# Engine assignment for evacuating the final token-major output transposes

A Trainium2 kernel in raw Bass, reviewed for correctness before it was run.

## The reference

~~~python
import jax, jax.numpy as jnp
from jax import lax
import numpy as np
D_MODEL = 1024
BATCH = 1
SEQ = 512
DEPTH = 4
DEC_BATCH = 1
DEC_SEQ = 64
PAST_LEN = 256
CHUNK = 64
N_MIXERS = 3
N_SB = (DEPTH + 2) // 3
N_CONV = (DEPTH + 1) // 3
N_GLA = DEPTH // 3
SB_HEADS = 16
SB_HEAD_DIM = D_MODEL // SB_HEADS
SB_Q_BLOCK = 128
CONV_WIDTH = 3
GLA_HEADS = 4
GLA_KEY_DIM = D_MODEL // 2
GLA_VALUE_DIM = D_MODEL
GLA_DK = GLA_KEY_DIM // GLA_HEADS
GLA_DV = GLA_VALUE_DIM // GLA_HEADS
GLA_GATE_RANK = 16
GLA_GATE_NORMALIZER = 16.0
GLA_IN_DIM = 2 * GLA_KEY_DIM + 2 * GLA_VALUE_DIM + GLA_GATE_RANK
MLP_HIDDEN = 4 * D_MODEL
NORM_EPS = 1e-6
kernel_name = 'hybrid_stickbreak_shortconv_gla_stream_step'
def rms_norm(x, gain):
    xf = x.astype(jnp.float32)
    y = xf * lax.rsqrt(jnp.mean(xf * xf, axis=-1, keepdims=True) + NORM_EPS)
    return (y * gain.astype(jnp.float32)).astype(x.dtype)
def sq_relu_mlp(x, w_up, w_down):
    h = jax.nn.relu(x @ w_up)
    return (h * h) @ w_down
def stick_breaking_block(q, k, v, q_pos, k_pos):
    z = jnp.einsum('bqhd,bkhd->bhqk', q.astype(jnp.float32), k.astype(jnp.float32)) * (SB_HEAD_DIM ** -0.5)
    mask = k_pos[None, :] < q_pos[:, None]
    log_not = jnp.where(mask, jax.nn.log_sigmoid(-z), 0.0)
    rev = lax.cumsum(log_not, axis=3, reverse=True)
    tail = jnp.pad(rev[..., 1:], ((0, 0), (0, 0), (0, 0), (0, 1)))
    a = jnp.where(mask, jnp.exp(jax.nn.log_sigmoid(z) + tail), 0.0)
    return jnp.einsum('bhqk,bkhd->bqhd', a, v.astype(jnp.float32))
def sb_project(h, w_qkv):
    b, t, _ = h.shape
    qkv = (h @ w_qkv).reshape(b, t, 3, SB_HEADS, SB_HEAD_DIM)
    return qkv[:, :, 0], qkv[:, :, 1], qkv[:, :, 2]
def sb_mix_prompt(h, w_qkv, w_o):
    b, t, _ = h.shape
    q, k, v = sb_project(h, w_qkv)
    nb = t // SB_Q_BLOCK
    q_blocks = q.reshape(b, nb, SB_Q_BLOCK, SB_HEADS, SB_HEAD_DIM).transpose(1, 0, 2, 3, 4)
    pos = jnp.arange(t, dtype=jnp.int32)
    pos_blocks = pos.reshape(nb, SB_Q_BLOCK)
    o = lax.map(lambda qp: stick_breaking_block(qp[0], k, v, qp[1], pos), (q_blocks, pos_blocks))
    o = o.transpose(1, 0, 2, 3, 4).reshape(b, t, D_MODEL).astype(h.dtype)
    return o @ w_o, k, v
def sb_mix_sample(h, cache_k, cache_v, w_qkv, w_o):
    b, t, _ = h.shape
    q, k, v = sb_project(h, w_qkv)
    past = cache_k.shape[1]
    k_all = jnp.concatenate([cache_k.astype(k.dtype), k], axis=1)
    v_all = jnp.concatenate([cache_v.astype(v.dtype), v], axis=1)
    q_pos = past + jnp.arange(t, dtype=jnp.int32)
    k_pos = jnp.arange(past + t, dtype=jnp.int32)
    o = stick_breaking_block(q, k_all, v_all, q_pos, k_pos).reshape(b, t, D_MODEL).astype(h.dtype)
    return o @ w_o, k, v
def short_conv_mix(h, conv_prefix, w_in, w_conv, w_out):
    gate_b, gate_c, xp = jnp.split(h @ w_in, 3, axis=-1)
    u = gate_c * xp
    u_ext = jnp.concatenate([conv_prefix.astype(u.dtype), u], axis=1)
    t = h.shape[1]
    y = w_conv[0] * u_ext[:, 0:t]
    for i in range(1, CONV_WIDTH):
        y = y + w_conv[i] * u_ext[:, i:i + t]
    return (gate_b * y) @ w_out, u_ext[:, -(CONV_WIDTH - 1):]
def gla_project(h, w_in, w_gk2, b_gk):
    b, t, _ = h.shape
    splits = [GLA_KEY_DIM, 2 * GLA_KEY_DIM, 2 * GLA_KEY_DIM + GLA_VALUE_DIM, 2 * GLA_KEY_DIM + 2 * GLA_VALUE_DIM]
    q, k, v, g_out, gk_low = jnp.split(h @ w_in, splits, axis=-1)
    gk = jax.nn.log_sigmoid((gk_low @ w_gk2 + b_gk).astype(jnp.float32)) / GLA_GATE_NORMALIZER
    def heads(a, dh):
        return a.reshape(b, t, GLA_HEADS, dh).transpose(0, 2, 1, 3).astype(jnp.float32)
    return heads(q, GLA_DK) * (GLA_DK ** -0.5), heads(k, GLA_DK), heads(v, GLA_DV), heads(gk, GLA_DK), g_out
def gla_chunk(state, q, k, v, g):
    L = q.shape[2]
    b = jnp.cumsum(g, axis=2)
    o_inter = jnp.einsum('bhld,bhde->bhle', q * jnp.exp(b), state)
    mask = jnp.tril(jnp.ones((L, L), dtype=bool))
    diff = b[:, :, :, None, :] - b[:, :, None, :, :]
    decay = jnp.exp(jnp.where(mask[:, :, None], diff, -jnp.inf))
    a = jnp.einsum('bhtd,bhsd,bhtsd->bhts', q, k, decay)
    o_intra = jnp.einsum('bhts,bhse->bhte', a, v)
    b_last = b[:, :, -1, :]
    new_state = jnp.exp(b_last)[..., None] * state + jnp.einsum('bhld,bhle->bhde', k * jnp.exp(b_last[:, :, None, :] - b), v)
    return new_state, o_inter + o_intra
def gla_output(o, g_out, norm_w, w_o, dtype):
    bsz, _, t, _ = o.shape
    o = o * lax.rsqrt(jnp.mean(o * o, axis=-1, keepdims=True) + NORM_EPS) * norm_w.astype(jnp.float32)
    o = o.transpose(0, 2, 1, 3).reshape(bsz, t, GLA_VALUE_DIM).astype(dtype)
    return (o * jax.nn.silu(g_out)) @ w_o
def gla_mix_prompt(h, w_in, w_gk2, b_gk, norm_w, w_o):
    bsz, t, _ = h.shape
    q, k, v, g, g_out = gla_project(h, w_in, w_gk2, b_gk)
    nc = t // CHUNK
    def to_chunks(a):
        return a.reshape(bsz, GLA_HEADS, nc, CHUNK, a.shape[-1]).transpose(2, 0, 1, 3, 4)
    def step(state, blk):
        return gla_chunk(state, *blk)
    s0 = jnp.zeros((bsz, GLA_HEADS, GLA_DK, GLA_DV), jnp.float32)
    s_final, o = lax.scan(step, s0, (to_chunks(q), to_chunks(k), to_chunks(v), to_chunks(g)))
    o = o.transpose(1, 2, 0, 3, 4).reshape(bsz, GLA_HEADS, t, GLA_DV)
    return gla_output(o, g_out, norm_w, w_o, h.dtype), s_final.astype(h.dtype)
def gla_mix_sample(h, state, w_in, w_gk2, b_gk, norm_w, w_o):
    q, k, v, g, g_out = gla_project(h, w_in, w_gk2, b_gk)
    s_new, o = gla_chunk(state.astype(jnp.float32), q, k, v, g)
    return gla_output(o, g_out, norm_w, w_o, h.dtype), s_new.astype(h.dtype)
def setup_inputs(seed: int = 0) -> dict:
    key = jax.random.key(seed)
    ks = jax.random.split(key, 24)
    f32 = jnp.float32
    def nrm(k, shape, scale=1.0):
        return jax.random.normal(k, shape, f32) * scale
    def w(k, shape, fan_in):
        return jax.random.normal(k, shape, f32) * (fan_in ** -0.5)
    def gain(k, shape):
        return 1.0 + 0.1 * jax.random.normal(k, shape, f32)
    return {
        'x_prompt': nrm(ks[0], (BATCH, SEQ, D_MODEL)),
        'x_sample': nrm(ks[1], (DEC_BATCH, DEC_SEQ, D_MODEL)),
        'cache_sb_k': nrm(ks[2], (N_SB, DEC_BATCH, PAST_LEN, SB_HEADS, SB_HEAD_DIM)),
        'cache_sb_v': nrm(ks[3], (N_SB, DEC_BATCH, PAST_LEN, SB_HEADS, SB_HEAD_DIM)),
        'state_conv': nrm(ks[4], (N_CONV, DEC_BATCH, CONV_WIDTH - 1, D_MODEL)),
        'state_gla': nrm(ks[5], (N_GLA, DEC_BATCH, GLA_HEADS, GLA_DK, GLA_DV), 0.5),
        'norm_mix': gain(ks[6], (DEPTH, D_MODEL)),
        'norm_mlp': gain(ks[7], (DEPTH, D_MODEL)),
        'sb_w_qkv': w(ks[8], (N_SB, D_MODEL, 3 * D_MODEL), D_MODEL),
        'sb_w_o': w(ks[9], (N_SB, D_MODEL, D_MODEL), D_MODEL),
        'conv_w_in': w(ks[10], (N_CONV, D_MODEL, 3 * D_MODEL), D_MODEL),
        'conv_w': w(ks[11], (N_CONV, CONV_WIDTH, D_MODEL), CONV_WIDTH),
        'conv_w_out': w(ks[12], (N_CONV, D_MODEL, D_MODEL), D_MODEL),
        'gla_w_in': w(ks[13], (N_GLA, D_MODEL, GLA_IN_DIM), D_MODEL),
        'gla_w_gk2': w(ks[14], (N_GLA, GLA_GATE_RANK, GLA_KEY_DIM), GLA_GATE_RANK),
        'gla_b_gk': nrm(ks[15], (N_GLA, GLA_KEY_DIM), 0.1),
        'gla_norm': gain(ks[16], (N_GLA, GLA_DV)),
        'gla_w_o': w(ks[17], (N_GLA, GLA_VALUE_DIM, D_MODEL), GLA_VALUE_DIM),
        'mlp_w_up': w(ks[18], (DEPTH, D_MODEL, MLP_HIDDEN), D_MODEL),
        'mlp_w_down': w(ks[19], (DEPTH, MLP_HIDDEN, D_MODEL), MLP_HIDDEN),
        'norm_final': gain(ks[20], (D_MODEL,)),
    }
def reference(x_prompt, x_sample, cache_sb_k, cache_sb_v, state_conv, state_gla,
              norm_mix, norm_mlp, sb_w_qkv, sb_w_o, conv_w_in, conv_w, conv_w_out,
              gla_w_in, gla_w_gk2, gla_b_gk, gla_norm, gla_w_o, mlp_w_up, mlp_w_down, norm_final):
    hp, hs = x_prompt, x_sample
    sb_k_p, sb_v_p, sb_k_s, sb_v_s = [], [], [], []
    conv_p, conv_s, gla_p, gla_s = [], [], [], []
    for i in range(DEPTH):
        j = i // N_MIXERS
        a_p = rms_norm(hp, norm_mix[i])
        a_s = rms_norm(hs, norm_mix[i])
        if i % N_MIXERS == 0:
            o_p, k_p, v_p = sb_mix_prompt(a_p, sb_w_qkv[j], sb_w_o[j])
            o_s, k_s, v_s = sb_mix_sample(a_s, cache_sb_k[j], cache_sb_v[j], sb_w_qkv[j], sb_w_o[j])
            sb_k_p.append(k_p); sb_v_p.append(v_p); sb_k_s.append(k_s); sb_v_s.append(v_s)
        elif i % N_MIXERS == 1:
            zero_prefix = jnp.zeros((a_p.shape[0], CONV_WIDTH - 1, D_MODEL), a_p.dtype)
            o_p, c_p = short_conv_mix(a_p, zero_prefix, conv_w_in[j], conv_w[j], conv_w_out[j])
            o_s, c_s = short_conv_mix(a_s, state_conv[j], conv_w_in[j], conv_w[j], conv_w_out[j])
            conv_p.append(c_p); conv_s.append(c_s)
        else:
            o_p, g_p = gla_mix_prompt(a_p, gla_w_in[j], gla_w_gk2[j], gla_b_gk[j], gla_norm[j], gla_w_o[j])
            o_s, g_s = gla_mix_sample(a_s, state_gla[j], gla_w_in[j], gla_w_gk2[j], gla_b_gk[j], gla_norm[j], gla_w_o[j])
            gla_p.append(g_p); gla_s.append(g_s)
        hp = hp + o_p
        hs = hs + o_s
        hp = hp + sq_relu_mlp(rms_norm(hp, norm_mlp[i]), mlp_w_up[i], mlp_w_down[i])
        hs = hs + sq_relu_mlp(rms_norm(hs, norm_mlp[i]), mlp_w_up[i], mlp_w_down[i])
    y_prompt = rms_norm(hp, norm_final)
    y_sample = rms_norm(hs, norm_final)
    return (y_prompt, y_sample,
            jnp.stack(sb_k_p), jnp.stack(sb_v_p), jnp.stack(sb_k_s), jnp.stack(sb_v_s),
            jnp.stack(conv_p), jnp.stack(conv_s), jnp.stack(gla_p), jnp.stack(gla_s))
_drawn_inputs = setup_inputs
def setup_inputs(seed=0):
    import zlib
    import numpy as np
    out = dict(_drawn_inputs(seed))
    spreads = {}
    factors = {}
    for name, (base, spread) in spreads.items():
        noise = np.random.default_rng([zlib.crc32(name.encode()), seed]).standard_normal(out[name].shape)
        drawn = base * np.exp(spread * noise) if base else spread * noise
        out[name] = __import__('jax').numpy.asarray(drawn.astype(out[name].dtype))
    for name, factor in factors.items():
        out[name] = (out[name] * factor).astype(out[name].dtype)
    return out
~~~

## The kernel before

This version failed with a data race:

~~~text
PsumBankConflict: PSUM bank conflict (core 0): PE WRITE(bank1) and the earlier DVE READ(bank1) both use PSUM bank 1, partitions 0-31, and nothing orders them: the earlier instruction is DVE instruction #1579 and engine PE is only synchronized with DVE instructions through #1578. Two engines may not access one 2048-byte PSUM bank within the same 32-partition quadrant at the same time, reads included and whether or not their bytes overlap (here partitions 0-127 on DVE and 0-63 on PE): the bank is one single-ported RAM per partition and the hardware does not arbitrate. On trn2 the NEFF runs to completion and NRT reports TRAINIUM_NC_ERROR_TYPE_PSUM_COLLISION (NRT_EXEC_COMPLETED_WITH_ERR, code 1004), a colliding read can return corrupted data and a colliding Activation or DVE write is mostly dropped; measured for every pairing of a PE write, an Activation read or write and a DVE read or write in one block, clean across quadrants and across banks. Order the two with a semaphore wait, or put them on different banks. (neuron-cc's scheduler fences such pairs, in a pass concourse does not run; Tile serializes the accesses to each PSUM bank.)
[cut]
~~~

Parts that the change does not touch are left out, as marked.

~~~python
from contextlib import ExitStack
import concourse.bass as bass
from concourse import mybir
F32 = mybir.dt.float32
F32R = mybir.dt.float32r
BF16 = mybir.dt.bfloat16
U8 = mybir.dt.uint8
ALU = mybir.AluOpType
ACT = mybir.ActivationFunctionType
P = 128
EPS = 1e-6
CLAMP = 2.0 ** 62
MASKED = -1e30
TRI = 8.0
D = 1024
KC = D // P
TP = 512
TS = 64
T = TP + TS
HALF = T // 2
NT = 5
SLAB = 256
HEADS = 16
HD = 64
PAST = 256
IN_SLABS = 3 * D // SLAB
OUT_SLABS = D // SLAB
GROUPS = 4
LAYER_SLABS = IN_SLABS + OUT_SLABS + GROUPS * 2 * OUT_SLABS
SLABS = 4 * LAYER_SLABS
V_MIX, V_MLP, V_FIN, V_CONV, V_BG, V_GN, V_STATE, V_ROWS = 0, 32, 64, 72, 96, 100, 102, 118
ZC = [0, 512, 1024, 1472]
COLS = 1472
GH = 4
GDK, GDV = 128, 256
GT = GH * T
TB_X, TB_VEC, TB_SB0, TB_GV, TB_GK, TB_SB3, TB_Y, TB_END = 0, 9, 10, 34, 44, 49, 73, 83
LEVELS = [0, 32, 16, 8, 4, 2, 1, 64]
def first_slab(layer):
# ... lines 40 to 42 left out
def trunk(nc, x_prompt, x_sample, cache_sb_k, cache_sb_v, state_conv, state_gla, norm_mix, norm_mlp, sb_w_qkv, sb_w_o,
          conv_w_in, conv_w, conv_w_out, gla_w_in, gla_w_gk2, gla_b_gk, gla_norm, gla_w_o, mlp_w_up, mlp_w_down,
          norm_final, y_prompt, y_sample, sb_k_p, sb_v_p, sb_k_s, sb_v_s, conv_p, conv_s, gla_p, gla_s):
    with ExitStack() as ctx:
        def sb(name, shape, dt):
            return ctx.enter_context(nc.sbuf_tensor(name, shape, dt))
        def sem(name):
            return ctx.enter_context(nc.semaphore(name))
        def passing(name, shape, dt):
            with nc.sbuf_tensor(name, shape, dt) as t:
                return t
        X = sb("X", [P, KC, T], F32)
# ... lines 55 to 79 left out
        bank = [ctx.enter_context(nc.psum_tensor(f"bank{i}", [P, 512], F32)) for i in range(8)]
# ... lines 81 to 126 left out
        KT = stg[:, 0:5120].rearrange("p (t f) -> p t f", t=NT)
        CK = stg[:, 5120:7168].rearrange("p (j f) -> p j f", j=2)
        VT = mixs[:, 0:5120].rearrange("p (t f) -> p t f", t=NT)
        CV = mixs[:, 5120:7168].rearrange("p (j f) -> p j f", j=2)
        CKT = mixs[:, 7168:9216].rearrange("p (c k) -> p c k", c=KC)
# ... lines 132 to 136 left out
        U = mixs[:, 0:KC * 580].rearrange("p (c t) -> p c t", c=KC)
        Y = [mixs[:, 4640 + 580 * i:4640 + 580 * i + 578] for i in range(2)]
# ... lines 139 to 141 left out
        SS = mixs[:, 7424:8448].rearrange("p (h e) -> p h e", h=GH)
# ... lines 143 to 150 left out
        SP_ = stg[:, 2560:3584].rearrange("p (h e) -> p h e", h=GH)
        Q, K = flat(0, 4), flat(4, 8)
        QI, KD = flat(16 - 8, 16 - 4), flat(16 - 4, 16)
        O = big[:, 0:KC, :]
        SQ = big[:, 8:16, :]
        RG, rtmp = mixs[:, 0:GT], mixs[:, GT:2 * GT]
        RG3 = RG.rearrange("p (h t) -> p h t", h=GH)
        G = big[:, 16:24, :]
# ... lines 159 to 183 left out
        def _(pe):
# ... lines 185 to 246 left out
            def stick_breaking(layer, sb_index):
# ... lines 248 to 261 left out
                def scores(h):
                    p, r, z = h // 2, HD * (h % 2), zbank[h % 2]
                    H = first + h
# ... lines 265 to 426 left out
            pe.wait_ge(norm_v, 5 * 8 + 1)
            to_token_major(TB_Y, big, 0)
        @block.scalar
        def _(act):
# ... lines 431 to 490 left out
            def stick_breaking(layer, sb_index):
# ... lines 492 to 501 left out
                def soft(h):
                    H = first + h
# ... lines 504 to 510 left out
                    act.wait_ge(clamped, H + 1)
                    act.activation(e, e, ACT.Ln, bias=1.0).then_inc(l_ready, 1)
                def weights(h):
                    H = first + h
                    z, e = zbank[h % 2], ebuf[h % 3]
                    act.wait_ge(carried, H + 1)
                    for n, b in enumerate((2, 1, 0)):
                        act.wait_ge(r_ready, 3 * H + (1, 2, 3)[n])
                        act.activation(e[:, ZC[b]:ZC[b + 1]], z[b][:, 0:ZC[b + 1] - ZC[b]], ACT.Exp,
                                       scale=1 / TRI).then_inc(a_ready, 1)
                def output(p):
                    act.wait_ge(av_done, first + 2 * p + 2)
                    if p == 0:
                        act.wait_ge(kv_stored, 16 * 4 * (sb_index + 1))
                    act.activation(hhi[:, p, 0:TP], obank[:, :], ACT.Copy)
                    act.activation(hhi[:, p, TP:T], osbank[:, 0:TS], ACT.Copy).then_inc(mix_hi, 1)
                soft(0)
                for h in range(HEADS):
                    if h + 1 < HEADS:
                        soft(h + 1)
                    if h % 2 == 0 and h:
                        output(h // 2 - 1)
                    weights(h)
                output(HEADS // 2 - 1)
            def convolution(layer):
                for c in range(KC):
                    act.wait_ge(g_ready, c + 1)
                    act.activation(hhi[:, c, :], Gt[c % 2], ACT.Copy).then_inc(mix_hi, 1)
                act.wait_ge(stored, 16 * 4)
            def linear_attention(layer):
                n = [0]
                def step(*args, **kw):
                    act.activation(*args, **kw).then_inc(ga, 1)
                    n[0] += 1
                act.wait_ge(gv, 4)
                step(dt_, Cs, ACT.Exp)
                act.wait_ge(gv, 5)
                step(dt_, dt_, ACT.Ln, bias=1.0)
                token_major(TB_GV, VT)
                act.wait_ge(gv, 10)
                act.wait_ge(ev_v, batches_before(TB_GV + 10, 0))
                act.wait_ge(ev_a, batches_before(TB_GV + 10, 1))
                step(QI, Cs, ACT.Exp, scale=-1 / 16)
                act.wait_ge(gp, 1)
                step(KD, KD, ACT.Exp, scale=1 / 16)
                ends = Cs3[:, :, 0:TP].rearrange("p h (t s) -> p h t s", t=4)[:, :, :, P - 1]
                step(dec[:, :, 0:4], ends, ACT.Exp, scale=-1 / 16)
                step(dec[:, :, 4:5], Cs3[:, :, T - 1:T], ACT.Exp, scale=-1 / 16)
                for li, half in enumerate(LEVELS):
                    if half:
                        act.wait_ge(lv_d, li)
                        d = d3[:, :, 0:TP] if half == 64 else dt_
                        act.activation(d, d, ACT.Exp, scale=1 / 16).then_inc(lv_e, 1)
                for t in range(NT):
                    b = TB_GK + t
                    if b % 2:
                        w = P if t < 4 else TS
                        evacuate(b, KD_t[0:w, t, :], bank[b % 8][0:w, :])
                for t in range(NT):
                    act.wait_ge(o_mm, t + 1)
                    bo = bank[0:2] if t % 2 == 0 else bank[4:6]
                    if t < 4:
                        for g in range(2):
                            mm = act.activation(O[:, 4 * g:4 * g + 4, t * P:(t + 1) * P],
                                                bo[g][:, :].rearrange("p (c t) -> p c t", c=4), ACT.Copy)
                    else:
                        mm = act.activation(O[:, :, TP:T], bo[0][:, :].rearrange("p (c t) -> p c t", c=8), ACT.Copy)
                    mm.then_inc(o_out, 1)
                act.wait_ge(o_out, NT)
                step(SQ[:, :, :], O[:, :, :], ACT.Square)
                assert n[0] == GA_SQ
                act.wait_ge(gv, GV_MS)
                step(RG, Cs, ACT.Ln)
                act.wait_ge(ga, GA_SQ + 1)
                step(RG, RG, ACT.Exp, scale=-0.5)
                act.wait_ge(gsum, GH)
                step(SQ[:, :, :], G[:, :, :], ACT.Exp, scale=-1.0)
                act.wait_ge(stored, 16 * 6)
                for c in range(KC):
                    act.wait_ge(g_ready, KC + c + 1)
                    act.activation(hhi[:, c, :], O[:, c, :], ACT.Copy).then_inc(mix_hi, 1)
            for layer in range(4):
                base = first_slab(layer)
                run(base, IN_SLABS, nothing, norm=2 * layer)
                (stick_breaking if layer in (0, 3) else convolution if layer == 1 else linear_attention)(
                    *((layer, layer // 3) if layer in (0, 3) else (layer,)))
                def residual(b, i, gain):
                    def epilogue(s, m):
                        act.wait_ge(ssq_add, 9 * i + 2 * s + m + 1)
                        act.wait_ge(acc_free, 2 * (b + s) + m + 5)
                        if gain is not None:
                            gained(i, 2 * s + m, gain)
                        squared(i, 2 * s + m)
                    return epilogue
                def hidden(b, g):
                    def epilogue(s, m):
                        act.wait_ge(acc_free, 2 * (b + s) + m + 5)
                        c = 2 * s + m
                        act.activation(sq_h[m], relu_t[m], ACT.Square).then_inc(hid_sq, 1)
                        act.activation(at(hhi, c), relu_t[m], ACT.Square).then_inc(hid_hi, 1)
                    return epilogue
                b = base + IN_SLABS
                run(b, OUT_SLABS, residual(b, 2 * layer + 1, V_MLP + 8 * layer))
                for g in range(GROUPS):
                    b = base + IN_SLABS + OUT_SLABS + 2 * OUT_SLABS * g
                    run(b, OUT_SLABS, hidden(b, g), norm=2 * layer + 1 if g == 0 else None)
                    last = g == GROUPS - 1
                    gain = V_MIX + 8 * (layer + 1) if layer < 3 else None
                    b += OUT_SLABS
                    run(b, OUT_SLABS, residual(b, 2 * layer + 2, gain) if last else nothing, last=last and layer == 3)
            act.wait_ge(norm_v, 5 * 8 + 1)
            act.activation(rt_l[:], rt_m[:], ACT.Ln).then_inc(norm_a, 1)
            act.wait_ge(norm_a, 2 * 8 + 1)
            act.activation(rt[:], rt_l[:], ACT.Exp, scale=-0.5).then_inc(norm_a, 1)
            act.wait_ge(norm_v, 5 * 8 + 5)
            for n in range(1, 10, 2):
                t, g = n // 2, n % 2
                w = P if t < 4 else TS
                act.wait_ge(tp_ready, TB_Y + n + 1)
                act.activation(VT[0:w, t, g * 512:(g + 1) * 512], bank[(TB_Y + n) % 8][0:w, :], ACT.Copy,
                               scale=rt[0:w, t:t + 1]).then_inc(ev_a, 1)
        @block.vector
        def _(dve):
            dve.sem_inc(w_lo, 2)
            dve.sem_inc(acc_free, 4)
            def split(n, u):
                dve.wait_ge(w_hi, n + 1)
                dve.tensor_tensor(wlo[:, u], raw[:, u], whi[:, u].bitcast(F32), ALU.subtract).then_inc(w_lo, 1)
            def run(base, count, epilogue, norm=None, last=False):
                def body(s, u):
                    if not (last and s == count - 1):
                        split(base + s + 1, 1 - u)
                    if norm is not None and isinstance(s, int) and s == 0:
                        inverse_root(norm)
                    for m in range(2):
                        dve.wait_ge(chunk_done, 2 * (base + s) + m + 4)
                        epilogue(s, u, m)
                slabs(dve, count, body, peel(count, norm, last))
            def at(t, j):
                return t[:, j, :] if isinstance(j, int) else t[:, bass.ds(j, 1), :]
            def part(t, j, cols_):
                return t[:, j, cols_] if isinstance(j, int) else t[:, bass.ds(j, 1), cols_]
            def normed(i, j, gain):
                dve.wait_ge(xg_hi, 8 * i + j + 1)
                g = vec[:, gain + j:gain + j + 1] if isinstance(j, int) else vec[:, bass.ds(gain + j, 1)]
                dve.scalar_tensor_tensor(at(alo, j), at(X, j), g, at(ahi, j).bitcast(F32), ALU.mult,
                                         ALU.subtract).then_inc(xg_ready, 1)
            def refine(y, mean, tmp, done, before):
                dve.tensor_tensor(tmp, y, y, ALU.mult).then_inc(done, 1)
                dve.wait_ge(done, before + 1)
                dve.tensor_tensor(tmp, tmp, mean, ALU.mult).then_inc(done, 1)
                dve.wait_ge(done, before + 2)
                dve.tensor_scalar(tmp, tmp, -0.5, 1.5, ALU.mult, ALU.add).then_inc(done, 1)
                dve.wait_ge(done, before + 3)
                dve.tensor_tensor(y, y, tmp, ALU.mult).then_inc(done, 1)
            def inverse_root(i):
                dve.wait_ge(norm_sum, i + 1)
                for h in range(2):
                    ins = dve.tensor_scalar(ms[:, h * HALF:(h + 1) * HALF], bank[6 + h][:, 0:HALF], -1 / (TRI * D), EPS,
                                            ALU.mult, ALU.add)
                ins.then_inc(norm_v, 1)
                dve.wait_ge(norm_a, 2 * i + 2)
                refine(rstd[:], ms, lt, norm_v, 5 * i + 1)
                dve.wait_ge(norm_v, 5 * i + 5)
            def evacuate(b, dst, src):
                dve.wait_ge(tp_ready, b + 1)
                dve.tensor_copy(dst, src).then_inc(ev_v, 1)
            def token_major(b0, dst):
                for n in range(10):
                    b = b0 + n
                    if b % 2 == 0:
                        t, g = n // 2, n % 2
                        w = P if t < 4 else TS
                        evacuate(b, dst[0:w, t, g * 512:(g + 1) * 512], bank[b % 8][0:w, :])
            for c in range(0, KC, 2):
                evacuate(c, X[:, c, 0:TP], bank[c][:, :])
            evacuate(8, X[:, :, TP:T], bank[0][:, :].rearrange("p (c t) -> p c t", c=KC))
            split(0, 0)
            for j in range(KC):
                normed(0, j, V_MIX)
            def project_out(s, u, m):
                for h in range(2):
                    hs = slice(h * HALF, (h + 1) * HALF)
                    ins = dve.tensor_tensor(part(big, 2 * s + m, hs), bank[4 * u + 2 * m + h][:, 0:HALF], rstd[:, hs],
                                            ALU.mult)
                ins.then_inc(acc_free, 1)
            def stick_breaking(layer, sb_index):
                b0 = TB_SB0 if sb_index == 0 else TB_SB3
                token_major(b0, VT)
                for n in range(4):
                    b = b0 + 10 + n
                    if b % 2 == 0:
                        evacuate(b, CKT[:, 2 * n:2 * n + 2, :].rearrange("p c k -> p (c k)"), bank[b % 8][:, :])
                token_major(b0 + 14, KT)
                first = HEADS * sb_index
                def softplus(h):
                    H = first + h
                    z, e = zbank[h % 2], ebuf[h % 3]
                    dve.wait_ge(e_ready, 3 * H + 3)
                    dve.tensor_scalar(e, e, CLAMP, None, ALU.min).then_inc(clamped, 1)
                    dve.wait_ge(l_ready, H + 1)
                    for b in range(3):
                        cs = slice(ZC[b], ZC[b + 1])
                        ins = dve.scalar_tensor_tensor(e[:, cs], z[b][:, 0:ZC[b + 1] - ZC[b]], 1 / TRI, e[:, cs],
                                                       ALU.mult, ALU.max)
                    ins.then_inc(sp_ready, 1)
                def output(p):
                    dve.wait_ge(mix_hi, 8 * layer + p + 1)
                    dve.tensor_tensor(hlo[:, p, 0:TP], obank[:, :], hhi[:, p, 0:TP].bitcast(F32), ALU.subtract)
                    dve.tensor_tensor(hlo[:, p, TP:T], osbank[:, 0:TS], hhi[:, p, TP:T].bitcast(F32),
                                      ALU.subtract).then_inc(mix_ready, 1)
                softplus(0)
                for h in range(HEADS):
                    if h + 1 < HEADS:
                        softplus(h + 1)
                    if h % 2 == 0 and h:
                        output(h // 2 - 1)
                output(HEADS // 2 - 1)
            def convolution(layer):
                for c in range(KC):
                    y = Y[c % 2]
                    w = [vec[:, V_CONV + 8 * i + c:V_CONV + 8 * i + c + 1] for i in range(3)]
                    dve.wait_ge(u_ready, c + 1)
                    if c >= 2:
                        dve.wait_ge(g_ready, c - 1)
                    dve.tensor_scalar(y, U[:, c, 0:578], w[0], None, ALU.mult).then_inc(y_ready, 1)
                    for i in (1, 2):
                        dve.wait_ge(y_ready, 3 * c + i)
                        dve.scalar_tensor_tensor(y, U[:, c, i:578 + i], w[i], y, ALU.mult, ALU.add).then_inc(y_ready, 1)
                    if c:
                        lo_part(layer, c - 1, Gt[(c - 1) % 2])
# ... lines 742 to 795 left out
                            dve.tensor_tensor(q3, s3, d3[:, :, 0:TP], ALU.mult).then_inc(lv_q, 1)
                        else:
                            dve.tensor_tensor(qt, Q, dt_, ALU.mult).then_inc(lv_q, 1)
                    mask = ident if half == 0 else lmask
                    for h in range(GH + (half != 64)):
                        dve.wait_ge(gl_mm, n + 1)
                        b = bank[n % 8]
                        if h < GH:
                            a, src = att[:, h, :].rearrange("p (t s) -> p t s", t=4), b[:, :].rearrange("p (t s) -> p t s", t=4)
                            rows, w, reps = P, P, 4
                        else:
                            a, src = ats[:, :, :], b[0:TS, 0:GH * TS].rearrange("p (t s) -> p t s", t=GH)
                            rows, w, reps = TS, TS, GH
                        if half == 0:
                            m = ident[0:rows, 0:w].unsqueeze(1).to_broadcast([rows, reps, w])
                            dve.tensor_tensor(a, src, m, ALU.mult).then_inc(gl_cp, 1)
                        else:
                            m = lmask[0:rows, li, 0:w].unsqueeze(1).to_broadcast([rows, reps, w])
                            dve.wait_ge(gl_cp, n)
                            dve.copy_predicated(a, m, src).then_inc(gl_cp, 1)
                        n += 1
                dve.wait_ge(gl_mm, n)
                for t in range(NT):
                    b = TB_GK + t
                    if b % 2 == 0:
                        w = P if t < 4 else TS
                        evacuate(b, KD_t[0:w, t, :], bank[b % 8][0:w, :])
                for t in range(NT):
                    bs = bank[2:4] if t % 2 == 0 else bank[6:8]
                    dve.wait_ge(s_mm, t + 1)
                    if t:
                        dve.wait_ge(s_new, 4 * t)
                    for h in range(GH):
                        src = bs[h // 2][:, (h % 2) * GDV:(h % 2 + 1) * GDV]
                        if t == 0:
                            dve.tensor_copy(SP_[:, h, :], src).then_inc(s_new, 1)
                        else:
                            s = SP_ if t < 4 else SS
                            dve.scalar_tensor_tensor(s[:, h, :], s[:, h, :], dec[:, h, t:t + 1], src, ALU.mult,
                                                     ALU.add).then_inc(s_new, 1)
                for h in range(GH):
                    dve.wait_ge(gsum, h + 1)
                    for half in range(2):
                        ins = dve.tensor_scalar(Cs3[:, h, half * HALF:(half + 1) * HALF], bank[2 * h + half][:, 0:HALF],
                                                -1 / (TRI * GDV), EPS, ALU.mult, ALU.add)
                    ins.then_inc(gv, 1)
                dve.wait_ge(ga, GA_SQ + 2)
                refine(RG, Cs, rtmp, gv, GV_MS)
                dve.wait_ge(ga, GA_SQ + 3)
                dve.wait_ge(gv, GV_MS + 4)
                dve.tensor_scalar(SQ[:, :, :], SQ[:, :, :], 1.0, None, ALU.add).then_inc(gv, 1)
                dve.wait_ge(gv, GV_MS + 5)
                dve.reciprocal(SQ[:, :, :], SQ[:, :, :]).then_inc(gv, 1)
                for c in range(KC):
                    w = vec[:, V_GN + c % 2:V_GN + c % 2 + 1]
                    dve.scalar_tensor_tensor(O[:, c, :], O[:, c, :], w, RG3[:, c // 2, :], ALU.mult,
                                             ALU.mult).then_inc(gv, 1)
                    if c:
                        lo_part(layer, c - 1, O[:, c - 1, :])
                lo_part(layer, KC - 1, O[:, KC - 1, :])
            for layer in range(4):
                base = first_slab(layer)
                run(base, IN_SLABS, project_out, norm=2 * layer)
                if layer in (0, 3):
                    stick_breaking(layer, layer // 3)
                elif layer == 1:
                    convolution(layer)
                else:
                    linear_attention(layer)
                def residual(b, i, gain):
                    def epilogue(s, u, m):
                        j = 2 * s + m
                        for h in range(2):
                            hs = slice(h * HALF, (h + 1) * HALF)
                            ins = dve.tensor_tensor(part(X, j, hs), bank[4 * u + 2 * m + h][:, 0:HALF], part(X, j, hs),
                                                    ALU.add)
                        ins.then_inc(acc_free, 1)
                        if gain == V_FIN:
                            dve.wait_ge(acc_free, 2 * (b + s) + m + 5)
                            dve.tensor_scalar(at(big, j), at(X, j), vec[:, gain + j:gain + j + 1], None,
                                              ALU.mult).then_inc(y_ev, 1)
                        elif gain is not None:
                            normed(i, j, gain)
                    return epilogue
                def hidden(b, g):
                    def epilogue(s, u, m):
                        c = 2 * s + m
                        n = 8 * (GROUPS * layer + g)
                        for h in range(2):
                            hs = slice(h * HALF, (h + 1) * HALF)
                            ins = dve.scalar_tensor_tensor(relu_t[m][:, hs], bank[4 * u + 2 * m + h][:, 0:HALF], 0.0, rstd[:, hs],
                                                           ALU.max, ALU.mult)
                        ins.then_inc(acc_free, 1)
                        dve.wait_ge(hid_hi, n + c + 1)
                        dve.tensor_tensor(at(hlo, c), sq_h[m], at(hhi, c).bitcast(F32),
                                          ALU.subtract).then_inc(hid_ready, 1)
                    return epilogue
                b = base + IN_SLABS
                run(b, OUT_SLABS, residual(b, 2 * layer + 1, V_MLP + 8 * layer))
                for g in range(GROUPS):
                    b = base + IN_SLABS + OUT_SLABS + 2 * OUT_SLABS * g
                    run(b, OUT_SLABS, hidden(b, g), norm=2 * layer + 1 if g == 0 else None)
                    b += OUT_SLABS
                    last = g == GROUPS - 1
                    gain = None if not last else V_MIX + 8 * (layer + 1) if layer < 3 else V_FIN
                    run(b, OUT_SLABS, residual(b, 2 * layer + 2, gain), last=last and layer == 3)
            dve.wait_ge(norm_sum, 9)
            dve.memset(rt_m[:], 1.0).then_inc(y_ev, 1)
            dve.wait_ge(y_ev, 9)
            dve.tensor_scalar(rt_m[:, 0:4], bank[0][:, 0:4], -1 / (TRI * D), EPS, ALU.mult, ALU.add)
            dve.tensor_scalar(rt_m[0:TS, 4:5], bank[0][0:TS, 4:5], -1 / (TRI * D), EPS, ALU.mult,
                              ALU.add).then_inc(norm_v, 1)
            dve.wait_ge(norm_a, 2 * 8 + 2)
            refine(rt[:], rt_m[:], rt_l[:], norm_v, 5 * 8 + 1)
            dve.wait_ge(norm_v, 5 * 8 + 5)
            for n in range(0, 10, 2):
                t, g = n // 2, n % 2
                w = P if t < 4 else TS
                dve.wait_ge(tp_ready, TB_Y + n + 1)
                dve.tensor_scalar(VT[0:w, t, g * 512:(g + 1) * 512], bank[(TB_Y + n) % 8][0:w, :], rt[0:w, t:t + 1],
                                  None, ALU.mult).then_inc(ev_v, 1)
        @block.gpsimd
        def _(pool):
            row = 0
            for src, n in ((norm_mix.rearrange("l (c p) -> (l c) p", p=P), 32),
                           (norm_mlp.rearrange("l (c p) -> (l c) p", p=P), 32),
                           (norm_final.rearrange("(c p) -> c p", p=P), 8),
                           (conv_w[0].rearrange("i (c p) -> (i c) p", p=P), 24),
                           (gla_b_gk[0].rearrange("(c p) -> c p", p=P), 4),
                           (gla_norm[0].rearrange("(c p) -> c p", p=P), 2),
                           (state_conv[0, 0].rearrange("i (c p) -> (i c) p", p=P), 16)):
                pool.dma_start(e2[row:row + n, 0:P], src).then_inc(vec_in, 16)
                row += n
            pool.dma_start(rank_raw[:], gla_w_in[0].rearrange("(k p) c -> p k c", p=P)[:, :, 3 * D:3 * D + 16])\
                .then_inc(rank_in, 16)
            pool.dma_start(CK, cache_sb_k[0, 0].rearrange("(j p) h d -> p j (h d)", p=P)).then_inc(ck_in, 16)
            steps = [0]
            def made(ins):
                ins.then_inc(pool_step, 1)
                steps[0] += 1
                pool.wait_ge(pool_step, steps[0])
            made(pool.memset(ident[:], 0.0))
            pool.affine_select(ident[:], ident[:], [[-1, P]], ALU.not_equal, 1.0, base=0,
                               channel_multiplier=1).then_inc(const_ready, 1)
            pool.memset(negones[:], -TRI).then_inc(const_ready, 1)
            made(pool.memset(negtri[:], -TRI))
            pool.affine_select(negtri[:], negtri[:], [[-1, P]], ALU.is_ge, 0.0, base=0,
                               channel_multiplier=1).then_inc(const_ready, 1)
            pool.memset(zerob[:], 0.0).then_inc(const_ready, 1)
            made(pool.memset(mask01[:], 1.0))
            for lo, hi in ((0, P), (P, 192)):
                made(pool.affine_select(mask01[:, lo:hi], mask01[:, lo:hi], [[1, hi - lo]], ALU.is_gt, 0.0, base=0,
                                        channel_multiplier=-1))
            pool.tensor_scalar(maskb[:], mask01[:], 1.0, -MASKED, ALU.subtract, ALU.mult).then_inc(const_ready, 1)
            pool.wait_ge(const_ready, 5)
            pool.tensor_copy(identb[:], ident[:]).then_inc(const_ready, 1)
            def at(t, j):
                return t[:, j, :] if isinstance(j, int) else t[:, bass.ds(j, 1), :]
            def add_squares(i):
                pool.memset(ssq, 0.0).then_inc(ssq_add, 1)
                with pool.Fori(0, KC) as j:
                    pool.wait_ge(ssq_add, 9 * i + 1 + j)
                    pool.wait_ge(sq_ready, 8 * i + 1 + j)
                    pool.tensor_tensor(ssq, ssq, sq_x, ALU.add).then_inc(ssq_add, 1)
            add_squares(0)
            lm = stg[:, 8192:8192 + P]
            for li, half in enumerate(LEVELS):
                if half:
                    made(pool.memset(lm, 1.0))
                    v = lm.rearrange("p (b s) -> p b s", s=2 * half)
                    nb = P // (2 * half)
                    for pattern, base, ch in (([[-2 * half, nb], [0, 2 * half]], 0, 1),
                                              ([[2 * half, nb], [0, 2 * half]], half - 1, -1),
                                              ([[0, nb], [1, 2 * half]], -half, 0)):
                        made(pool.affine_select(v, v, pattern, ALU.is_ge, 0.0, base=base, channel_multiplier=ch))
                    made(pool.tensor_copy(lmask[:, li, :], lm))
            def stick_breaking(layer, sb_index):
                first = HEADS * sb_index
                b0 = TB_SB0 if sb_index == 0 else TB_SB3
                pool.wait_ge(chunk_done, 2 * (first_slab(layer) + IN_SLABS) + 3)
                pool.dma_start(CV, cache_sb_v[sb_index, 0].rearrange("(j p) h d -> p j (h d)", p=P)).then_inc(cv_in, 16)
                pool.wait_ge(ev_v, batches_before(b0 + 24, 0))
                pool.wait_ge(ev_a, batches_before(b0 + 24, 1))
                for src, d_p, d_s in ((KT, sb_k_p, sb_k_s), (VT, sb_v_p, sb_v_s)):
                    pool.dma_start(d_p[sb_index, 0].rearrange("(t p) h d -> p t (h d)", p=P),
                                   src[:, 0:4, :]).then_inc(kv_stored, 16)
                    pool.dma_start(d_s[sb_index, 0].rearrange("p h d -> p (h d)"), src[0:TS, 4, :]).then_inc(kv_stored, 16)
                for h in range(HEADS):
                    H = first + h
                    s, cr = ebuf[h % 3], carry[h % 2]
                    pool.wait_ge(sp_ready, H + 1)
                    if h >= 2:
                        pool.wait_ge(r_ready, 3 * (H - 1))
                    for lo in (0, 512, 1024):
                        pool.tensor_tensor(s[:, lo:lo + P], s[:, lo:lo + P], mask01[:, 0:P], ALU.mult)
                    pool.tensor_tensor(s[:, 1280:1472], s[:, 1280:1472], mask01[:], ALU.mult).then_inc(sp_masked, 1)
                    pool.wait_ge(sp_masked, H + 1)
                    made(pool.tensor_tensor(cr[:, 512:640], s[:, 1152:1280], s[:, 1280:1408], ALU.add))
                    pool.tensor_copy(cr[:, 384:512], s[:, 1024:1152])
                    pool.tensor_tensor(cr[:, 640:704], s[:, 960:1024], s[:, 1408:1472], ALU.add)
                    made(pool.tensor_copy(cr[:, 704:768], s[:, 1408:1472]))
                    pool.tensor_copy(cr[:, 0:128], s[:, 512:640])
                    pool.tensor_tensor(cr[:, 128:384], s[:, 640:896], cr[:, 384:640], ALU.add).then_inc(carried, 1)
            def convolution(layer):
                pool.wait_ge(chunk_done, 2 * (first_slab(layer) + IN_SLABS) + 3)
                pool.memset(U[:, :, 0:2], 0.0)
                made(pool.tensor_copy(U[:, :, 514:516],
                                      vec[:, V_STATE:V_STATE + 16].rearrange("p (i c) -> p c i", i=2)))
                pool.wait_ge(acc_free, 2 * (first_slab(layer) + IN_SLABS) + 4)
                def gate(c):
                    g, y = Gt[c % 2], Y[c % 2]
                    pool.wait_ge(y_ready, 3 * c + 3)
                    if c >= 2:
                        pool.wait_ge(mix_ready, 8 * layer + c - 1)
                    pool.tensor_tensor(g[:, 0:TP], y[:, 0:TP], big[:, c, 0:TP], ALU.mult)
                    pool.tensor_tensor(g[:, TP:T], y[:, 514:578], big[:, c, TP:T], ALU.mult).then_inc(g_ready, 1)
                for c in range(KC):
                    pool.tensor_tensor(U[:, c, 2:514], big[:, 8 + c, 0:TP], big[:, 16 + c, 0:TP], ALU.mult)
                    pool.tensor_tensor(U[:, c, 516:580], big[:, 8 + c, TP:T], big[:, 16 + c, TP:T],
                                       ALU.mult).then_inc(u_ready, 1)
                    if c:
                        gate(c - 1)
                gate(KC - 1)
                pool.wait_ge(u_ready, KC)
                for i in range(2):
                    for dst, at_ in ((conv_p, 512), (conv_s, 578)):
                        pool.dma_start(dst[0, 0, i].rearrange("(c p) -> p c", p=P).unsqueeze(2),
                                       U[:, :, at_ + i:at_ + i + 1], allow_slow_non_contiguous=True).then_inc(stored, 16)
            def linear_attention(layer):
                pool.wait_ge(gv, 10)
                pool.wait_ge(ev_v, batches_before(TB_GV + 10, 0))
# ... lines 1027 to 1088 left out
STORES = 4 + 2 + 2
CONSTS = 6
VEC_DMAS = 7
GA_SQ = 7
GV_MS = 15
INPUTS = ["x_prompt", "x_sample", "cache_sb_k", "cache_sb_v", "state_conv", "state_gla", "norm_mix", "norm_mlp",
          "sb_w_qkv", "sb_w_o", "conv_w_in", "conv_w", "conv_w_out", "gla_w_in", "gla_w_gk2", "gla_b_gk", "gla_norm",
          "gla_w_o", "mlp_w_up", "mlp_w_down", "norm_final"]
OUTPUTS = [(1, 512, 1024), (1, 64, 1024), (2, 1, 512, 16, 64), (2, 1, 512, 16, 64), (2, 1, 64, 16, 64),
           (2, 1, 64, 16, 64), (1, 1, 2, 1024), (1, 1, 2, 1024), (1, 1, 4, 128, 256), (1, 1, 4, 128, 256)]
def kernel(**inputs):
# ... lines 1100 to 1104 left out
    for name in INPUTS:
        a = np.ascontiguousarray(inputs[name])
        arrays[f"in_{name}"] = a
        args.append(nc.dram_tensor(f"in_{name}", a.shape, mybir.dt.from_np(a.dtype), kind="ExternalInput").ap())
    for i, shape in enumerate(OUTPUTS):
        args.append(nc.dram_tensor(f"out_{i}", shape, F32, kind="ExternalOutput").ap())
# ... lines 1111 to 1114 left out
~~~

## The change

The last stage transposes the trunk output in `big` to token-major through ten PSUM batches numbered from `TB_Y`. ScalarE and VectorE share the evacuation into `VT`, scaling each token row by `rt`. Everywhere else in the kernel a batch belongs to an engine by the parity of its global number: even to VectorE, odd to ScalarE. The edit derives the start of both final loops from `TB_Y`, so that they follow the same rule and TensorE's bank-reuse waits name the engine that really reads the bank.

~~~diff
--- before.py
+++ after.py
@@ -622,9 +622,9 @@
             act.activation(rt_l[:], rt_m[:], ACT.Ln).then_inc(norm_a, 1)
             act.wait_ge(norm_a, 2 * 8 + 1)
             act.activation(rt[:], rt_l[:], ACT.Exp, scale=-0.5).then_inc(norm_a, 1)
             act.wait_ge(norm_v, 5 * 8 + 5)
-            for n in range(1, 10, 2):
+            for n in range((TB_Y + 1) % 2, 10, 2):
                 t, g = n // 2, n % 2
                 w = P if t < 4 else TS
                 act.wait_ge(tp_ready, TB_Y + n + 1)
                 act.activation(VT[0:w, t, g * 512:(g + 1) * 512], bank[(TB_Y + n) % 8][0:w, :], ACT.Copy,
@@ -907,9 +907,9 @@
                               ALU.add).then_inc(norm_v, 1)
             dve.wait_ge(norm_a, 2 * 8 + 2)
             refine(rt[:], rt_m[:], rt_l[:], norm_v, 5 * 8 + 1)
             dve.wait_ge(norm_v, 5 * 8 + 5)
-            for n in range(0, 10, 2):
+            for n in range((TB_Y + 0) % 2, 10, 2):
                 t, g = n // 2, n % 2
                 w = P if t < 4 else TS
                 dve.wait_ge(tp_ready, TB_Y + n + 1)
                 dve.tensor_scalar(VT[0:w, t, g * 512:(g + 1) * 512], bank[(TB_Y + n) % 8][0:w, :], rt[0:w, t:t + 1],
~~~

## The check

The check is the build for the chip, then a run in the instruction-level simulator with its race detector on. The run must end, and the outputs must be finite and agree with the reference within bounds. The ways it can end:

A. it passes
B. a data race: two accesses to the same memory (SBUF, PSUM or DRAM) that nothing orders, a PSUM bank conflict among them
C. a semaphore race: a wait that different increments can meet, or an increment or clear that is not ordered with a wait and can change what the wait sees
D. deadlock or hang: instructions wait on each other for ever, whether the build finds the cycle, the simulator stops, or the run times out
E. NaN or inf turns up in an output or on the way
F. wrong values: finite, but they differ from the reference by more than the check allows
G. a read of memory that was never written or still holds another tile's data, or an access out of bounds
H. the build refuses the kernel: no space, an operand or instruction that the hardware rules do not allow, or a check of the builder such as low-precision accumulation
I. the chip stops the program with an error

## The review, before the run

**Bank reuse by TensorE (the reported conflict).** `TB_Y` is 73 and batch b lives in `bank[b % 8]`. The ten batches 73..82 therefore use banks 1,2,3,4,5,6,7,0,1,2, and only batches 81 (bank 1) and 82 (bank 2) reuse a bank within the stage.

The rest of the kernel gives even b to DVE through `ev_v` and odd b to ACT through `ev_a`. Both `token_major` (`if b % 2 == 0`) and the GK loops do this. The old final loops went by the parity of n, which is inverted when `TB_Y` is odd: DVE read batch 73 while PE's wait before batch 81 counted `ev_a`. That fits the report, which names PE partitions 0-63 (t = 4) on bank 1.

After the edit:
- ACT starts at (73+1)%2 = 0, so n = 0,2,4,6,8 and b = 73,75,77,79,81, all odd.
- DVE starts at 73%2 = 1, so n = 1,3,5,7,9 and b = 74,76,78,80,82, all even.

Together they cover all ten batches once.

**Counts.**
- Odd batches through 73 number 37, so ACT's 37th `ev_a` increment is now batch 73. That is the read PE must see before writing batch 81.
- Even batches through 74 number 38, so DVE's 38th `ev_v` is batch 74, needed before batch 82.
- Totals are 42 on `ev_v` and 41 on `ev_a`, the same as before because each loop still has five trips. A store wait at `batches_before(TB_END, …)` is met exactly.

**Deadlock.** PE batch 81 needs ACT's batch 73, which needs `tp_ready` 74 and `norm_v` 45. `norm_v` 45 comes from `refine`, which needs `norm_a` 18 from ACT's Exp. PE only needs `norm_v` 41 to start. There is no cycle.

**Bank 0.** DVE reads the norm sums from `bank[0]` before `norm_v` 41, and PE waits `norm_v, 5 * 8 + 1` before any output transpose. Batch 80 therefore cannot overwrite them early.

**ACT against DVE on PSUM.** ACT reads banks 1,3,5,7,1 and DVE reads 2,4,6,0,2. They are disjoint, so the two readers cannot collide.

**`VT` writes.** ACT now writes the g = 0 halves and DVE the g = 1 halves, which are disjoint slices. Older users of `mixs` are ordered:
- ACT has waited for `norm_v` 45, which covers DVE.
- DVE has waited for `norm_a` 18 and `norm_sum` 9.
- The layer 3 `VT` stores were awaited by ACT at `kv_stored`, 16*4*2, long before.

**`rt`.** Both engines wait `norm_v` 45 before using `rt[0:w, t:t + 1]`. `rt_m` is memset to 1.0 first and `y_ev` reaches 9 (eight chunks plus the memset). `w` is 64 for t = 4, matching the rows that PE writes.

**Operands.** ACT's Copy with a per-partition scale and DVE's `tensor_scalar` multiply give the same result; only the halves are exchanged. Both forms were already in the kernel.

**Numerics elsewhere.**
- The vector rows 32+32+8+24+4+2+16 = 118 match `V_ROWS` and the offsets.
- The convolution columns 512/578 for the stored prefixes are right.
- The stick-breaking carry slices match the packed causal layout.
- The final refinement y(1.5 − 0.5·mean·y²) is the proper Newton step.

**Least trusted place.** The omitted PE code and store block deserve the least trust. The PE wait is inferred from the parity convention and the tool message. The previous run stopped at batch 81, so its output values were never compared. The conflict came in the last two batches, so earlier ordering, bank use and uninitialised reads were already exercised up to that point. A value error in the hidden linear-attention levels cannot be excluded from this text.

Chances: A 83%, B 5%, C 1%, D 2%, E 1%, F 6%, G 1%, H 1%, I 0%.

Forecast: A.

## The result

The version passed the check.

## Why

The two runs differ only in the start values of the two final loops. Before the edit the check failed with a `PsumBankConflict` on bank 1; after it the check passes. That pair shows that the parity of those loops was the reported fault, and that nothing else in the kernel fails the check.

**Which engine reads which batch.** A batch b uses `bank[b % 8]`. `token_major` on VectorE takes `if b % 2 == 0`, and the `TB_GK` loop on ScalarE takes `if b % 2`, so ownership goes by the global number. `TB_SB3` is 49, also odd, and is served through that test.

The old final loops went by n instead. With `TB_Y` = 73 this gave VectorE the odd batches 73 to 81 and ScalarE the even ones 74 to 82. Had `TB_Y` been even, the old and new starts would be the same.

**Bank reuse.** The ten batches use banks 1, 2, 3, 4, 5, 6, 7, 0, 1, 2. Batch 81 is n = 8, hence t = 4 with 64 rows, and it reuses the bank of batch 73. The tool's "partitions 0-127 on DVE and 0-63 on PE" fits that pair.

After the edit ScalarE's n = 0, 2, 4, 6, 8 are batches 73 to 81 and VectorE's n = 1, 3, 5, 7, 9 are 74 to 82. Batch 73 is then the 37th odd batch and batch 74 the 38th even one. A TensorE wait that counts `ev_a` or `ev_v` by parity now covers the true reader. That wait stands in omitted lines, so its form is inferred from the convention and from the two results.

The message also says TensorE was synchronised "through #1578". That suits a wait on ScalarE, which had itself passed `act.wait_ge(norm_v, 5 * 8 + 5)`: it would bring in VectorE's refinement but not VectorE's next read. The instruction numbers cannot be counted from the text.

**First use of the banks in this stage.** VectorE reads the last accumulators and the norm sums in `bank[0]` before its increment to `norm_v` 41. TensorE holds at `pe.wait_ge(norm_v, 5 * 8 + 1)` before `to_token_major(TB_Y, big, 0)`.

**The scale `rt`.** Both engines wait for `norm_v` 45, the last of the four increments in `refine`. The exchange of engines therefore leaves the scale complete for each.

**Counts.** Each loop keeps five trips, so `ev_v` and `ev_a` gain the same totals as before. Each batch is still read once, and each half of `VT` is written once.

**Slips that would have broken it (not run).** Changing only ScalarE's loop would have made both engines take n = 0, 2, 4, 6, 8. They would read the same banks with nothing between them, and the g = 1 halves of `VT` would keep old data. Indexing the bank by `n` alone would have paired a reader with the wrong transpose, and waiting for a lower `tp_ready` count could have let it read before its transpose was done.

**Not settled.** The evidence does not give the margin of the output errors, nor the exact TensorE and store waits. The earlier run shows nothing about whether its values would have agreed.

## On a chip

The pass leaves open how far the chip's activation tables move the values: the Trainium skill page "ScalarE: Activation LUTs" reports measured `exp` errors of up to 165 ULP over inputs in [1, 2) on trn2, and nothing shown says whether the simulator follows those tables. The Newton step in `refine` is in the code to correct the Ln/Exp inverse root, but no chip run is shown.

## The review in hindsight

The forecast was right. The deciding step was to list the batches after the edit, "so n = 0,2,4,6,8 and b = 73,75,77,79,81, all odd", and to set them beside the parity rule of `token_major`. It then counted the 37th `ev_a` and the 38th `ev_v` increments and checked that the totals did not move, which answers the deadlock question for a store wait on those totals; that wait itself stands in omitted lines.

It also marked the TensorE wait as inferred, which is correct, since that line is left out.

Two small flaws remain. Under bank reuse on entry it treated only `bank[0]`, although the last residual also leaves accumulators in other banks; the same line, `pe.wait_ge(norm_v, 5 * 8 + 1)`, covers those VectorE reads. And "The previous run stopped at batch 81" is stated as a fact, while the message names no batch; batch 81 is the best fit to its engines, bank and partitions.

## What to carry to other kernels

When consumers of a ring of PSUM banks are split by parity, derive the parity from the global batch number everywhere, because a local index agrees with it only while the base is even. After changing who evacuates a batch, list batch, bank and engine for every trip, and check that the producer's wait for reuse counts the semaphore of the engine that really reads the bank. Reads count too: the Trainium skill page "PSUM — Partial Sum Buffer" says that accesses by two different engines to one bank and 32-partition quadrant at the same time collide, even at different addresses.
